# A change to a kernel

A Trainium2 kernel in Tile for eight cores. Each change is traced through the code before it is run; then its result is given, and at the end why.

## The inputs

From the reference program:

~~~python
D_MODEL = 2048
BATCH = 1
SEQ = 1024
DEPTH = 1
CHUNK = 64
D_MIX = D_MODEL
EPS = 1e-6
A_WIDTH = D_MIX // 4
A_GROUPS = 4
A_GDIM = A_WIDTH // A_GROUPS
A_BLOCK = 128
B_HEAD_DIM = 64
B_HEADS = (D_MIX // 2) // B_HEAD_DIM
B_KV_HEADS = 4
B_GQA = B_HEADS // B_KV_HEADS
B_WIDTH = B_HEADS * B_HEAD_DIM
B_KV_WIDTH = B_KV_HEADS * B_HEAD_DIM
WINDOW = 128
WIN_CHUNKS = WINDOW // CHUNK
BAND = WIN_CHUNKS * CHUNK
C_WIDTH = D_MIX - A_WIDTH - B_WIDTH
POOL_SIZES = (2, 4, 8, 16)
C_GROUPS = 4
C_GDIM = C_WIDTH // C_GROUPS
REL_BUCKETS = 32
REL_MAX_DIST = 128
IN_SIZES = (A_WIDTH, A_WIDTH, A_WIDTH,
            B_WIDTH, B_KV_WIDTH, B_KV_WIDTH, B_WIDTH,
            C_WIDTH, C_WIDTH)
D_IN = A_WIDTH * 3 + B_WIDTH * 2 + B_KV_WIDTH * 2 + C_WIDTH * 2
kernel_name = "hybrid_gmlp_swa_pool_streaming_encoder"
_drawn_inputs = setup_float32
def setup_float32(seed: int = 0) -> dict:
    key = jax.random.key(0)
    ks = jax.random.split(key, 13)
    f32 = jnp.float32
    n = lambda k, shape: jax.random.normal(k, shape, dtype=f32)
    return {
        "x": n(ks[0], (BATCH, SEQ, D_MODEL)),
        "norm_g": 1.0 + 0.1 * n(ks[1], (DEPTH, D_MODEL)),
        "w_in": n(ks[2], (DEPTH, D_MODEL, D_IN)) * D_MODEL ** -0.5,
        "a_ln_g": 1.0 + 0.1 * n(ks[3], (DEPTH, A_WIDTH)),
        "a_ln_b": 0.1 * n(ks[4], (DEPTH, A_WIDTH)),
        "a_w_s": n(ks[5], (DEPTH, A_GROUPS, A_BLOCK, A_BLOCK)) * A_BLOCK ** -0.5,
        "a_b_s": 1.0 + 0.1 * n(ks[6], (DEPTH, A_GROUPS, A_BLOCK)),
        "b_sinks": n(ks[7], (DEPTH, B_HEADS)),
        "rel_bias": 0.5 * n(ks[8], (REL_BUCKETS, B_HEADS)),
        "c_w_pool": n(ks[9], (DEPTH, C_GROUPS, C_GDIM, C_GDIM)) * C_GDIM ** -0.5,
        "c_scale": 1.0 + 0.1 * n(ks[10], (DEPTH, C_WIDTH)),
        "w_out": n(ks[11], (DEPTH, D_MIX, D_MODEL)) * D_MIX ** -0.5,
        "final_g": 1.0 + 0.1 * n(ks[12], (D_MODEL,)),
    }
def setup_float32(seed=0):
    import zlib
    import numpy as np
    out = dict(_drawn_inputs(seed))
    spreads = {}
    factors = {'a_ln_g': 3.791,
     'a_ln_b': 3.707,
     'a_b_s': 2.991,
     'b_sinks': 33.159,
     'rel_bias': 3.246,
     'c_scale': 2.752}
    for name, (base, spread) in spreads.items():
        noise = np.random.default_rng([zlib.crc32(name.encode()), seed]).standard_normal(out[name].shape)
        drawn = base * np.exp(spread * noise) if base else spread * noise
        out[name] = __import__('jax').numpy.asarray(drawn.astype(out[name].dtype))
    for name, factor in factors.items():
        out[name] = (out[name] * factor).astype(out[name].dtype)
    return out
def setup_inputs():
    return {k: jnp.asarray(v).astype(jnp.bfloat16) for k, v in setup_float32(0).items()}
~~~

## The kernel

This version passes the check below. Lines that stand in the diff are not repeated here, as marked.

~~~python
import math
import numpy as np
import ml_dtypes
from concourse import mybir, bass
from concourse.libnrt import PhysicalAddress, get_dma_mask_from_physical, logical_to_physical_core_id
bf = mybir.dt.bfloat16
f32 = mybir.dt.float32
ACTF = mybir.ActivationFunctionType
OP = mybir.AluOpType
AX = mybir.AxisListType
EPS = 1e-6
NEG = -1e30
def input_shard_spec():
    q = ("core_b", "hbm")
    return {
        "x": (None, "core_a", q),
        "norm_g": (None, q), "a_ln_g": (None, q), "a_ln_b": (None, q),
        "a_w_s": (None, q, None, None), "a_b_s": (None, q, None),
        "b_sinks": (None, q), "rel_bias": (None, q),
        "c_w_pool": (None, q, None, None), "c_scale": (None, q),
        "w_out": (None, None, q), "final_g": (q,),
    }
def _buckets(rel):
    nb = 16
    ret = (rel > 0).astype(np.int32) * nb
    n = np.abs(rel)
    me = nb // 2
    large = me + (np.log(np.maximum(n, 1).astype(np.float32) / me)
                  / np.float32(math.log(128 / me)) * (nb - me)).astype(np.int32)
    large = np.minimum(large, nb - 1)
    return (ret + np.where(n < me, n, large)).astype(np.int32)
def _tables():
    cb = np.zeros((128, 576), np.float32)
    i = np.arange(128)
    cb[i, i] = 1.0
    d = np.arange(64)
    cb[d, 128 + d] = 0.125
    cb[d, 128 + 64 + d] = 0.125
    cb[64 + d, 256 + d] = 1.0
    cb[64 + d, 256 + 64 + d] = 1.0
    m = np.arange(191)
    cb[_buckets(m - 127), 384 + m] = 1.0
    cb[32, 384 + 191] = 1.0
    pf = np.zeros((8, 32), np.float32)
    mk = np.zeros((8, 128), np.float32)
    for r in range(8):
        h, c = r // 4, r % 4
        w = 2 << c
        pf[r, 0:3] = [c >= 1, c >= 2, c >= 3]
        pf[r, 3] = 1.0 / w
        pf[r, 4] = float(h)
        t = np.arange(1, 17)
        pf[r, 8:24] = (w / np.minimum(t, w)) if h == 0 else 1.0
        if h == 0:
            mk[r, 0:64] = NEG
    return cb, pf, mk
def _peers(arm):
    base = arm.logical - arm.logical % 8
    ph = [logical_to_physical_core_id(base + r, arm.node_id_4, trn_type="TRN2") for r in range(8)]
    return arm.logical % 8, ph
def kernel(tc, ins, outs):
    nc = tc.nc
    V, S, G, T = nc.vector, nc.scalar, nc.gpsimd, nc.tensor
    out = outs[0]
    x, w_in, w_out = ins["x"], ins["w_in"], ins["w_out"]
    cb_np, pf_np, mk_np = _tables()
    cb_d = nc.inline_tensor(cb_np.astype(ml_dtypes.bfloat16), name="ctab")
    pf_d = nc.inline_tensor(pf_np, name="pftab")
    mk_d = nc.inline_tensor(mk_np.astype(ml_dtypes.bfloat16), name="mktab")
    from contextlib import ExitStack
    with ExitStack() as st:
        sb = st.enter_context(tc.sbuf_pool(name="sb", bufs=1))
        wk = st.enter_context(tc.sbuf_pool(name="wk", bufs=2))
        ps = st.enter_context(tc.psum_pool(name="ps", bufs=1))
        dr = st.enter_context(tc.tile_pool(name="dr", bufs=1, space=bass.MemoryType.DRAM))
        cb = sb.tile([128, 576], bf, name="cb")
        ident = cb[:, 0:128]
        selk = cb[:, 128:256]
        selv = cb[:, 256:384]
        oneh = cb[0:33, 384:576]
        vec = sb.tile([32, 128], bf, name="vec")
        xr = sb.tile([128, 4, 512], bf, name="xr")
        def xload(i, eng):
# ... lines 84 to 98 stand in the diff
        dstA = sb.tile([128, 3, 2, 512], bf, name="dstA")
        fin = sb.tile([128, 4, 8, 2, 129], f32, name="fin")
        ssx = sb.tile([128, 8], f32, name="ssx")
        wz = sb.tile([128, 512], bf, name="wz")
        V.memset(wz[:], 0.0)
# ... lines 104 to 121 stand in the diff
                g = r - r % 4
                for src, dst_of_slot, sem in items:
                    dsts = []
                    for k in range(4):
                        if g + k == r:
                            continue
                        pa = PhysicalAddress.from_phys(ph[g + k])
                        slot = (r - (g + k)) % 4 - 1
                        dsts.append(bass.Dst(dst_of_slot(slot), rid=pa.rid, pnc=pa.pnc, write_sem=sem.sem))
                    cc.remote_dma_fused([bass.RemoteDMATransfer(dma_engine_mask=0xFFFF, srcs=[src], dsts=dsts)])
        def gather(src, dst_of_slot, sem, acquire):
            sends([(src, dst_of_slot, sem)])
            cc.wait_inc(sem, 48, acquire=acquire)
        def wload(eng, name, j, width, start, groups=1, stride=0):
            r0 = ((pid + j) % 4) * 512
            t = sb.tile([128, 4, groups * width], bf, name=f"{name}{j}")
            for g in range(groups):
                eng.dma_start(out=t[:, :, g * width:(g + 1) * width], in_=w_in[0, bass.ds(r0, 512), bass.ds(start + g * stride, width)].rearrange("(k p) e -> p k e", p=128))
            return t
        wq, wkv, wva, wuag, wgb, wxgc = [], [], [], [], [], []
        def load1(j, eng):
            wq.append(wload(eng, "wq", j, 256, c * 256 + 1536))
            wgb.append(wload(eng, "wgb", j, 256, c * 256 + 3072))
        load1(0, nc.sync)
        load1(1, nc.scalar)
        ones1 = sb.tile([1, 128], bf, name="ones1")
        V.memset(ones1[:], 1.0)
        nhalf = sb.tile([128, 8], f32, name="nhalf")
        G.memset(nhalf[:], -0.5)
        qbd = []
        for i in range(2):
            t = sb.tile([128, 8, 128], bf, name=f"qbd{i}")
            G.memset(t[:], 0.0)
            qbd.append(t)
        EARLY = {mybir.EngineType.PE, mybir.EngineType.DVE, mybir.EngineType.Activation}
        with tc.manual_schedule(engines=EARLY):
            junk = sb.tile([128, 512], bf, name="junk")
            for b in range(4):
                S.activation(junk[:], xr[:, b, :], ACTF.Square, accum_out=ssx[:, b:b + 1])
            eps = sb.tile([128, 1], f32, name="eps")
            V.memset(eps[:], EPS)
            nc.sync.dma_start(out=cb[:, 128:576], in_=cb_d[:, 128:576])
            relb = sb.tile([33, 4], bf, name="relb")
            nc.sync.dma_start(out=relb[0:32, :], in_=ins["rel_bias"][:, :])
            nc.sync.dma_start(out=relb[32:33, :], in_=ins["b_sinks"][0:1, :])
# ... lines 167 to 174 stand in the diff
                load1(j, nc.sync)
            def wps(shape, dt, name):
                return ps.tile(shape, dt, name=name, tag="w", bufs=3)
            warm = wps([128, 512], f32, "warm")
            for i in range(9):
                T.matmul(warm[:], wz[:, 0:128], wz[:], start=True, stop=True)
            vps = wps([128, 8], bf, "vps")
            vecT = sb.tile([128, 8], f32, name="vecT")
            T.transpose(vps[:, 0:4], vec[0:4, :], ident[0:4, 0:4])
            V.tensor_copy(vecT[:, 0:4], vps[:, 0:4])
            wkeep = ps.tile([128, 256], f32, name="wkeep", tag="hal")
            for k in range(4):
                tp = wps([128, 512], bf, "tp")
                T.matmul(wkeep[:], wz[:, 0:128], wz[:, 0:256], start=True, stop=True)
                for b in range(4):
                    T.transpose(tp[:, 128 * b:128 * b + 128], xr[:, b, k * 128:(k + 1) * 128], ident)
                V.tensor_scalar(xT[:, k, :], tp[:], vecT[:, k:k + 1], None, OP.mult)
            def xpiece(k):
                return (xT[:, k], lambda s: xT[:, 4 + 4 * s + k], cc.sems[k])
            sends([xpiece(0), xpiece(1), (ssx[:], lambda s: dstX[:, s, :], cc.sems[4]), xpiece(2), xpiece(3)])
# ... lines 195 to 214 stand in the diff
                wva.append(wload(nc.sync, "wva", j, 128, c * 128 + 512))
            aw = sb.tile([128, 128], bf, name="aw")
            nc.sync.dma_start(out=aw[:], in_=ins["a_w_s"][0, 0])
            abs_ = sb.tile([1, 128], bf, name="abs_")
            nc.sync.dma_start(out=abs_[:], in_=ins["a_b_s"][0, 0:1, :])
            alb = sb.tile([128, 128], bf, name="alb")
            nc.sync.dma_start(out=alb[:], in_=ins["a_ln_b"][0:1, :].partition_broadcast(128))
            for j in range(4):
                wuag.append(wload(nc.sync, "wuag", j, 128, c * 128, 2, 1024))
            for j in range(4):
                wxgc.append(wload(nc.sync, "wxgc", j, 128, c * 128 + 4096, 2, 512))
            wpl = sb.tile([128, 128], bf, name="wpl")
            nc.sync.dma_start(out=wpl[:], in_=ins["c_w_pool"][0, 0])
            gbc = sb.tile([128, 512], bf, name="gbc")
            nc.sync.dma_start(out=gbc[:], in_=ins["final_g"][None, :].partition_broadcast(128))
            woB, woAC = [], []
            for j in range(4):
                cj = (pid + j) % 4
                t = sb.tile([128, 2, 512], bf, name=f"woB{j}")
                nc.sync.dma_start(out=t[:], in_=w_out[0, bass.ds(cj * 256 + 512, 256), :].rearrange("(k p) e -> p k e", p=128))
                woB.append(t)
            for j in range(4):
                cj = (pid + j) % 4
                t = sb.tile([128, 2, 512], bf, name=f"woAC{j}")
                nc.sync.dma_start(out=t[:, 0, :], in_=w_out[0, bass.ds(cj * 128, 128), :])
                nc.sync.dma_start(out=t[:, 1, :], in_=w_out[0, bass.ds(cj * 128 + 1536, 128), :])
                woAC.append(t)
            def acct(name):
                return ps.tile([128, 512], f32, name=name, tag="acc", bufs=4)
            aq = [acct(f"aq{i}") for i in range(2)]
            agb = [acct(f"agb{i}") for i in range(2)]
            def mm1(k, what="gq"):
                j, kk = k // 4, k % 4
                for ch, at, wt in (("g", agb, wgb), ("q", aq, wq)):
                    if ch in what:
                        for i in range(2):
                            T.matmul(at[i][:], wt[j][:, kk, 128 * i:128 * i + 128], xT[:, k, :], start=k == 0, stop=k == 15)
            for k in range(4):
                mm1(k)
            for k in (4, 8, 12):
                mm1(k)
            vp2 = wps([128, 2], bf, "vp2")
            T.transpose(vp2[:], vec2[:], ident[0:2, 0:2])
            V.tensor_copy(vecT[:, 4:6], vp2[:])
            gln = vecT[:, 4:5]
            csc = vecT[:, 5:6]
            scr = dr.tile([2, 128, 192], bf, name="scr")
            brow = sb.tile([128, 2, 192], bf, name="brow")
            sink = sb.tile([128, 2], f32, name="sink")
            for p in range(2):
                bp = wps([128, 192], f32, "bp")
                for hh in range(2):
                    T.matmul(bp[64 * hh:64 * hh + 64, :], relb[:, 2 * p + hh:2 * p + hh + 1].to_broadcast([33, 64]), oneh, start=True, stop=True)
                V.tensor_copy(brow[:, p, :], bp[:])
                V.tensor_copy(sink[:, p:p + 1], bp[:, 191:192])
            nc.scalar.dma_start(out=scr[:].rearrange("a p m -> p a m"), in_=brow[:])
            bias = sb.tile([128, 2, 128], bf, name="bias")
            sv = scr[:]
            for hh in range(2):
                src = bass.AP(sv.tensor, sv.offset + hh * 64 * 192 + 63, [[191, 64], [128 * 192, 2], [1, 128]])
                nc.scalar.dma_start(out=bias[64 * hh:64 * hh + 64, :, :], in_=src)
            for k in (5, 9, 13, 6):
                mm1(k)
            rt = sb.tile([128, 8], f32, name="rt")
            V.tensor_tensor(rt[:], ssx[:], dstX[:, 0, :], OP.add)
            V.tensor_tensor(rt[:], rt[:], dstX[:, 1, :], OP.add)
            V.tensor_tensor(rt[:], rt[:], dstX[:, 2, :], OP.add)
            V.tensor_scalar(rt[:], rt[:], 1.0 / 2048, EPS, OP.mult, OP.add)
            rtok = sb.tile([128, 8], f32, name="rtok")
# ... lines 284 to 290 stand in the diff
            rps = wps([128, 512], f32, "rps")
            for b in range(4):
                for i in range(2):
                    T.matmul(rps[:, 128 * b:128 * b + 128], rhl[:, i, b:b + 1].to_broadcast([128, 128]), ident, start=i == 0, stop=i == 1)
            S.copy(rb[:, 64:576], rps[:])
            G.tensor_scalar(rh[:], rb[:, 64:576], 0.5, None, OP.mult)
            mm1(10)
            for what in "gq":
# ... lines 299 to 310 stand in the diff
                th = wk.tile([128, 512], bf, name="th")
                S.activation(th[:], gh[:], ACTF.Tanh)
                return gh, th
            def gate2(ght, sg):
                V.scalar_tensor_tensor(sg, ght[1][:], 1.0, ght[0][:], OP.add, OP.mult)
            sgb = sb.tile([128, 2, 512], bf, name="sgb")
# ... lines 317 to 325 stand in the diff
                return s
            def softA(s, p):
                mx = wk.tile([128, 4], f32, name="mx", bufs=4)
                V.reduce_max(mx[:], s[:], AX.X)
                nm = wk.tile([128, 4], f32, name="nm", bufs=4)
                V.tensor_scalar(nm[:], mx[:], sink[:, p:p + 1], -1.0, OP.max, OP.mult)
                den = wk.tile([128, 4], f32, name="den", bufs=4)
                P = wk.tile([128, 4, 128], bf, name="P", bufs=4)
                for n in range(4):
                    S.activation(P[:, n, :], s[:, n, :], ACTF.Exp, bias=nm[:, n:n + 1], accum_out=den[:, n:n + 1])
                es = wk.tile([128, 4], f32, name="es", bufs=4)
                S.activation(es[:], nm[:], ACTF.Exp, bias=sink[:, p:p + 1])
                return P, den, es
            def softB(t, on_act=False):
                P, den, es = t
                V.tensor_tensor(den[:], den[:], es[:], OP.add)
                rd = wk.tile([128, 4], f32, name="rd")
                V.reciprocal(rd[:], den[:])
                for n in range(4):
                    if on_act:
                        S.activation(P[:, n, :], P[:, n, :], ACTF.Copy, scale=rd[:, n:n + 1])
                    else:
                        V.tensor_scalar(P[:, n, :], P[:, n, :], rd[:, n:n + 1], None, OP.mult)
            def ptrans(hf, p, t):
                pt = wps([128, 4, 128], bf, "pt")
                for n in range(4):
                    T.transpose(pt[:, n, :], t[0][:, n, :], ident)
                S.copy(PT[hf][:, :, p, :], pt[:])
            mixB = sb.tile([128, 4, 2, 128], bf, name="mixB")
            def pv(hf):
                for t2 in range(2):
                    tb = 2 * hf + t2
                    y = wps([128, 2, 2, 2, 64], f32, "y")
                    for n2 in range(2):
                        n = 2 * t2 + n2
                        T.matmul(y[:, n2].rearrange("p a b q -> p (a b q)"), vv[:, 4 * hf + n, :],
                                 PT[hf][:, n, :, :].rearrange("p a q -> p (a q)"), start=True, stop=True)
                    for hh in range(2):
                        sl = slice(64 * hh, 64 * hh + 64)
                        V.tensor_tensor(mixB[sl, tb, :, :].rearrange("p a (n q) -> p a n q", q=64),
                                        y[sl, :, :, hh, :].rearrange("p n a q -> p a n q"),
                                        sgb[sl, :, 128 * tb:128 * tb + 128].rearrange("p a (n q) -> p a n q", q=64), OP.mult)
            g0 = gate1(agb[0])
            g1 = gate1(agb[1])
            def qev(i):
                for hh in range(2):
                    sl = slice(64 * hh, 64 * hh + 64)
                    V.tensor_tensor(qbd[i][sl, :, 64 * hh:64 * hh + 64], aq[i][sl, :].rearrange("p (n q) -> p n q", q=64),
                                    rb[sl, 64:576].rearrange("p (n q) -> p n q", q=64), OP.mult)
            qev(0)
            gate2(g0, sgb[:, 0])
# ... lines 377 to 397 stand in the diff
                for k in range(lo, hi):
                    for b in range(4):
                        T.matmul(ava[:, b, :], xT[:, k, 128 * b:128 * b + 128], wva[k // 4][:, k % 4, :], start=k == 0 and b == 0, stop=k == 15, skip_group_check=True)
            vv = sb.tile([128, 8, 128], bf, name="vv")
            def vpt(hf):
                vp = wps([128, 4, 128], f32, "vp")
                for n in range(4):
                    o = 64 * (4 * hf + n)
                    T.matmul(vp[:, n, :], kv[:, o:o + 128], selv, start=True, stop=True)
                V.tensor_copy(vv[:, 4 * hf:4 * hf + 4, :], vp[:])
# ... lines 408 to 433 stand in the diff
                S.activation(vg[:, b, :], ava[:, b, :], ACTF.Gelu, scale=rtok[:, b:b + 1], accum_out=st_own[:, b:b + 1])
            for b in range(4):
                S.activation(junk[:, 0:128], vg[:, b, :], ACTF.Square, accum_out=st_own[:, 4 + b:5 + b])
# ... lines 437 to 451 stand in the diff
            V.tensor_tensor(sa[:], sa[:], dstS[:, 2, :], OP.add)
            V.tensor_scalar(sa[:], sa[:], 1.0 / 512, None, OP.mult)
            va2 = sb.tile([128, 4], f32, name="va2")
            V.tensor_tensor(va2[:], sa[:, 0:4], sa[:, 0:4], OP.mult)
            V.tensor_tensor(va2[:], sa[:, 4:8], va2[:], OP.subtract)
# ... lines 457 to 481 stand in the diff
            ptrans(1, 1, t11)
            s2 = sb.tile([128, 528], f32, name="s2", tag="sB")
            V.scalar_tensor_tensor(s2[:, 3:528], s1[:, 1:526], pf[:, 0:1], s1[:, 3:528], OP.mult, OP.add)
            s3 = sb.tile([128, 528], f32, name="s3", tag="sA")
            V.scalar_tensor_tensor(s3[:, 7:528], s2[:, 3:524], pf[:, 1:2], s2[:, 7:528], OP.mult, OP.add)
            s4 = sb.tile([128, 528], f32, name="s4", tag="sB")
            V.scalar_tensor_tensor(s4[:, 15:528], s3[:, 7:520], pf[:, 2:3], s3[:, 15:528], OP.mult, OP.add)
            V.tensor_tensor(s4[:, 16:32], s4[:, 16:32], pf[:, 8:24], OP.mult)
            pooled = sb.tile([128, 512], bf, name="pooled")
            V.scalar_tensor_tensor(pooled[:], s4[:, 16:528], pf[:, 3:4], x0[:, 16:528], OP.mult, OP.subtract)
            ug = sb.tile([128, 512], bf, name="ug")
            S.activation(ug[:], us[:], ACTF.Gelu)
            vn = sb.tile([128, 4, 128], bf, name="vn")
            nb = sb.tile([128, 4], f32, name="nb")
            V.scalar_tensor_tensor(nb[:], sa[:, 0:4], -1.0, lr[:], OP.mult, OP.mult)
            for b in range(4):
                S.activation(vn[:, b, :], vg[:, b, :], ACTF.Identity, scale=lr[:, b:b + 1], bias=nb[:, b:b + 1])
# ... lines 499 to 507 stand in the diff
            V.scalar_tensor_tensor(ych[:], yc[:], csc, g2[0][:], OP.mult, OP.mult)
            V.scalar_tensor_tensor(mixA[:, 1, :], g2[1][:], 1.0, ych[:], OP.add, OP.mult)
            gather(mixA[:, 1], lambda s: dstA[:, s, 1], cc.sems[8], [dstA[:, :, 1]])
            aga = acct("a2")
            half(aga, wuag, 128, 0, 8)
            ya = wps([128, 4, 128], f32, "ya")
            for b in range(4):
                T.matmul(ya[:, b, :], vn[:, b, :], awT[:], start=True, stop=True)
            z = sb.tile([128, 4, 128], bf, name="z")
            V.scalar_tensor_tensor(z[:], ya[:], gln, atab[:].unsqueeze(1).to_broadcast([128, 4, 128]), OP.mult, OP.add)
            zu = sb.tile([128, 512], bf, name="zu")
            V.tensor_tensor(zu[:], z[:].rearrange("p a b -> p (a b)"), ug[:], OP.mult)
            half(aga, wuag, 128, 8, 16)
            g3 = gate1(aga)
            V.tensor_tensor(zu[:], zu[:], g3[0][:], OP.mult)
            V.scalar_tensor_tensor(mixA[:, 0, :], g3[1][:], 1.0, zu[:], OP.add, OP.mult)
            gather(mixA[:, 0], lambda s: dstA[:, s, 0], cc.sems[9], [dstA[:, :, 0]])
            acc = {}
            def mmo(a, lhs, rhs, e, start, stop):
                T.matmul(a, lhs, rhs[:, e * 256:e * 256 + 256] if e is not None else rhs, start=start, stop=stop)
            def outB(tb, e=None):
                if e is None:
                    acc[tb] = acct("ao")
                a = acc[tb][:] if e is None else acc[tb][e][:]
                for j in range(4):
                    for p in range(2):
                        lhs = mixB[:, tb, p, :] if j == 0 else dstB[:, j - 1, tb, p, :]
                        mmo(a, lhs, woB[j][:, p, :], e, j == 0 and p == 0, False)
            def outA(tb, p, e=None):
                a = acc[tb][:] if e is None else acc[tb][e][:]
                tsl = slice(128 * tb, 128 * tb + 128)
                for j in range(4):
# ... lines 540 to 546 stand in the diff
                    sq, at = o[:, 0, 128:129], lambda rk: fin[:, tb, rk]
                else:
                    cs = slice(256 * e, 256 * e + 256)
                    a, xs, gs, n, o = acc[tb][e][:], xr[:, tb, cs], gbc[:, cs], 256, fin[:, tb, 0, e]
                    ob = o[:, 0:128].bitcast(bf)
                    sq, at = o[:, 128:129], lambda rk: fin[:, tb, rk, e]
                r = wk.tile([128, n], f32, name="r")
                V.tensor_tensor(r[:], a, xs, OP.add)
                S.activation(junk[:, 0:n], r[:], ACTF.Square, accum_out=sq)
                rv, gv = r[:], gs
# ... lines 557 to 585 stand in the diff
            outA(0, 1)
            outA(0, 0)
            done(0)
# ... lines 589 to 600 stand in the diff
            for e in range(2):
                outB(3, e)
# ... lines 603 to 607 stand in the diff
~~~

## The check

Each version is built for the chip and then run in the instruction-level simulator with its race detector on. The run must end, and the outputs must be finite and agree with the reference within bounds. A version can fail by a data race, a semaphore race, a deadlock, NaN or inf, wrong values, a read of memory that it has not written, or a refusal by the build. The simulator fills memory that was never written with NaN and refuses most reads of bytes that still belong to an earlier tile. Tile gives a tile its slot at its first write; tiles of one tag take their slots in the order in which the code first writes them, while other ready work may be reordered; a deadlock over slots is found when the kernel is built.

## Change 1, to the kernel above

~~~diff
--- before.py
+++ after.py
@@ -84,15 +84,14 @@
             eng.dma_start(out=xr[:, :, 256 * i:256 * i + 256], in_=x[0, :, 256 * i:256 * i + 256].rearrange("(t p) d -> p t d", p=128))
         xload(0, nc.sync)
         nc.scalar.dma_start(out=cb[:, 0:128], in_=cb_d[:, 0:128])
-        nc.scalar.dma_start(out=vec[0:4, :], in_=ins["norm_g"][0].rearrange("(k p) -> k p", p=128))
+        nc.sync.dma_start(out=vec[0:4, :], in_=ins["norm_g"][0].rearrange("(k p) -> k p", p=128))
         xload(1, nc.sync)
         pid = nc.partition_id()
         pid_sp = nc.sync.partition_id()
         c = pid % 4
         xT = sb.tile([128, 16, 512], bf, name="xT")
-        hx = sb.tile([128, 4, 64], bf, name="hx")
-        halo = sb.tile([128, 16, 64], bf, name="halo")
-        rth = sb.tile([128, 1], f32, name="rth")
+        kv = sb.tile([128, 576], bf, name="kv")
+        x0 = sb.tile([128, 528], f32, name="x0")
         dstX = sb.tile([128, 3, 8], f32, name="dstX")
         dstS = sb.tile([128, 3, 8], f32, name="dstS")
         dstB = sb.tile([128, 3, 4, 2, 128], bf, name="dstB")
@@ -104,18 +103,12 @@
         V.memset(ssx[:], 0.0)
         wjunk = sb.tile([128, 8], bf, name="wjunk")
         S.activation(wjunk[:], wz[:, 0:8], ACTF.Gelu)
-        V.memset(fin[:, 0], 0.0)
-        V.memset(fin[:, 1, 0:4], 0.0)
-        V.memset(rth[:], 0.0)
-        G.memset(halo[:], 0.0)
-        G.memset(fin[:, 2], 0.0)
-        G.memset(fin[:, 3, 0:2], 0.0)
-        for t in (fin[:, 1, 4:8], fin[:, 3, 2:5], fin[:, 3, 5:8]):
-            t = t.rearrange("p a b c -> p (a b c)")
-            S.activation(t, wz[:, 0:1].to_broadcast([128, t.shape[1]]), ACTF.Copy)
+        G.memset(kv[:, 0:64], 0.0)
+        G.memset(x0[:, 0:16], 0.0)
+        G.memset(fin[:, 0, 1, 0, 0:1], 0.0)
         cc = st.enter_context(tc.collective(
             replica_groups=[list(range(8))],
-            shared_outs=[xT[:, 4:16], halo[:], rth[:], dstX[:], dstS[:], dstB[:], dstA[:], fin[:]], sems=17))
+            shared_outs=[xT[:, 4:16], kv[:, 0:64], x0[:, 0:16], dstX[:], dstS[:], dstB[:], dstA[:], fin[:, 0, 1, 0, 0:1]], sems=20))
         def sends(items):
             for arm in tc.SwitchCoreId([mybir.EngineType.Pool], n=256):
                 r, ph = _peers(arm)
@@ -167,8 +160,8 @@
             vec2 = sb.tile([2, 128], bf, name="vec2")
             nc.sync.dma_start(out=vec2[0:1, :], in_=ins["a_ln_g"][0:1, :])
             nc.sync.dma_start(out=vec2[1:2, :], in_=ins["c_scale"][0:1, :])
-            mk = sb.tile([1, 128], bf, name="mk")
-            nc.sync.dma_start(out=mk[:], in_=mk_d[bass.ds(pid, 1), :])
+            mk = sb.tile([128, 128], bf, name="mk")
+            nc.sync.dma_start(out=mk[:], in_=mk_d[bass.ds(pid, 1), :].partition_broadcast(128))
             pf = sb.tile([128, 32], f32, name="pf")
             nc.sync.dma_start(out=pf[:], in_=pf_d[bass.ds(pid, 1), :].partition_broadcast(128))
             for j in range(2, 4):
@@ -195,20 +188,24 @@
             for k in range(4):
                 cc.wait_inc(cc.sems[k], 48, acquire=[xT[:, 4 + k], xT[:, 8 + k], xT[:, 12 + k]])
             cc.wait_inc(cc.sems[4], 48, acquire=[dstX[:]])
-            def to_die1(src, dst_at, sem, targets):
+            V.memset(fin[:, :, 0, :, 128:129], 0.0)
+            for tb in range(4):
+                t = fin[:, tb, 1:8].rearrange("p a b c -> p (a b c)")
+                if tb < 2:
+                    V.memset(t, 0.0)
+                else:
+                    S.activation(t, wz[:, 0:1].to_broadcast([128, t.shape[1]]), ACTF.Copy)
+            def to_die1(src, dst, sem):
                 for arm in tc.SwitchCoreId([mybir.EngineType.Pool], n=256):
                     r, ph = _peers(arm)
                     if r >= 4:
-                        cc.wait_inc(sem, 8 * (4 if len(targets(0)) == 4 else 1), acquire=[dst_at(None)])
+                        cc.wait_inc(sem, 8, acquire=[dst])
                         continue
-                    for k in targets(r):
-                        pa = PhysicalAddress.from_phys(ph[4 + k])
-                        m = get_dma_mask_from_physical(ph[r], ph[4 + k])
-                        assert bin(m).count("1") == 8
-                        cc.remote_dma_fused([bass.RemoteDMATransfer(dma_engine_mask=m, srcs=[src], dsts=[
-                            bass.Dst(dst_at((r - k) % 4), rid=pa.rid, pnc=pa.pnc, write_sem=sem.sem)])])
-            G.tensor_copy(hx[:], xT[:, 0:4, 448:512])
-            to_die1(hx[:], lambda j: halo[:] if j is None else halo[:, 4 * j:4 * j + 4], cc.sems[15], lambda r: range(4))
+                    pa = PhysicalAddress.from_phys(ph[4 + r])
+                    m = get_dma_mask_from_physical(ph[r], ph[4 + r])
+                    assert bin(m).count("1") == 8
+                    cc.remote_dma_fused([bass.RemoteDMATransfer(dma_engine_mask=m, srcs=[src], dsts=[
+                        bass.Dst(dst, rid=pa.rid, pnc=pa.pnc, write_sem=sem.sem)])])
             for j in range(4):
                 wkv.append(wload(nc.sync, "wkv", j, 64, c * 64 + 2560, 2, 256))
             for j in range(4):
@@ -284,7 +281,6 @@
             G.tensor_tensor(rtok[:], rt[:], nhalf[:], OP.pow)
             rb = sb.tile([128, 576], f32, name="rb")
             rh = sb.tile([128, 512], f32, name="rh")
-            to_die1(rtok[:, 3:4], lambda j: rth[:], cc.sems[16], lambda r: [r])
             rhl = sb.tile([128, 2, 8], bf, name="rhl")
             V.tensor_copy(rhl[:, 0, :], rtok[:])
             V.tensor_tensor(rhl[:, 1, :], rtok[:], rhl[:, 0, :], OP.subtract)
@@ -299,12 +295,10 @@
                 for k in (14, 7, 11, 15):
                     mm1(k, what)
         with tc.manual_schedule(engines=EARLY):
-            def half(a, wt, off, lo, hi, extra=None):
+            def half(a, wt, off, lo, hi):
                 for k in range(lo, hi):
                     w = wt[k // 4][:, k % 4, off:off + 128]
                     T.matmul(a[:], w, xT[:, k, :], start=k == 0, stop=k == 15)
-                    if extra is not None:
-                        T.matmul(extra[:], w, halo[:, k, 48:64], start=k == 0, stop=k == 15)
             def gate1(a):
                 gh = wk.tile([128, 512], bf, name="gh")
                 V.tensor_tensor(gh[:], a[:], rh[:], OP.mult)
@@ -317,9 +311,10 @@
             PT = [sb.tile([128, 4, 2, 128], bf, name=f"PT{hf}") for hf in range(2)]
             def logits(hf, p):
                 s = wps([128, 4, 128], f32, "s")
-                T.matmul(s[:], ident, bias[:, p, :].unsqueeze(1).to_broadcast([128, 4, 128]), start=True, stop=False, skip_group_check=True)
-                if hf == 0:
-                    T.matmul(s[:, 0, :], ones1[:], mk[:], start=False, stop=False, skip_group_check=True)
+                o = 1 - hf
+                if o:
+                    T.matmul(s[:, 0, :], ident, bias0[:, p, :], start=True, stop=False, skip_group_check=True)
+                T.matmul(s[:, o:], ident, bias[:, p, :].unsqueeze(1).to_broadcast([128, 4 - o, 128]), start=not o, stop=False, skip_group_check=True)
                 for n in range(4):
                     cn = 4 * hf + n
                     T.matmul(s[:, n, :], qbd[p][:, cn, :], k2[:, 64 * cn:64 * cn + 128], start=False, stop=n == 3, skip_group_check=True)
@@ -377,21 +372,17 @@
             qev(1)
             gate2(g1, sgb[:, 1])
             akv = acct("a2")
-            hkv = ps.tile([128, 64], f32, name="hkv", tag="hal")
             for k in range(16):
-                w = wkv[k // 4][:, k % 4, :]
-                T.matmul(akv[:], w, xT[:, k, :], start=k == 0, stop=k == 15)
-                T.matmul(hkv[:], w, halo[:, k, :], start=k == 0, stop=k == 15)
-            rh2 = sb.tile([128, 2], bf, name="rh2")
-            V.tensor_copy(rh2[:, 0:1], rth[:])
-            V.tensor_tensor(rh2[:, 1:2], rth[:], rh2[:, 0:1], OP.subtract)
-            rps2 = wps([128, 64], f32, "rps2")
-            for i in range(2):
-                T.matmul(rps2[:], rh2[64:128, i:i + 1].to_broadcast([64, 128]), ident[64:128, 64:128], start=i == 0, stop=i == 1)
-            S.copy(rb[:, 0:64], rps2[:])
-            kv = sb.tile([128, 576], bf, name="kv")
-            V.tensor_tensor(kv[:, 0:64], hkv[:], rb[:, 0:64], OP.mult)
+                T.matmul(akv[:], wkv[k // 4][:, k % 4, :], xT[:, k, :], start=k == 0, stop=k == 15)
             V.tensor_tensor(kv[:, 64:576], akv[:], rb[:, 64:576], OP.mult)
+            to_die1(kv[:, 512:576], kv[:, 0:64], cc.sems[18])
+            bias0 = sb.tile([128, 2, 128], bf, name="bias0")
+            V.tensor_tensor(bias0[:], bias[:], mk[:].unsqueeze(1).to_broadcast([128, 2, 128]), OP.add)
+            awp = wps([128, 128], bf, "awp")
+            T.transpose(awp[:], aw[:], ident)
+            awT = sb.tile([128, 128], bf, name="awT")
+            V.tensor_copy(awT[:], awp[:])
+            V.memset(awT[64:128, 0:64], 0.0)
             ava_ = acct("a2")
             ava = ava_[:].rearrange("p (b e) -> p b e", b=4)
             def va(lo, hi):
@@ -408,26 +399,19 @@
             va(0, 8)
             k2 = sb.tile([128, 576], bf, name="k2")
             kp = wps([128, 512], f32, "kp")
-            T.matmul(kp[:], selk, kv[:, 0:512], start=True, stop=True)
-            S.copy(k2[:, 0:512], kp[:])
-            kp2 = wps([128, 64], f32, "kp2")
-            T.matmul(kp2[:], selk, kv[:, 512:576], start=True, stop=True)
-            S.copy(k2[:, 512:576], kp2[:])
-            vpt(0)
-            va(8, 11)
+            T.matmul(kp[:], selk, kv[:, 64:576], start=True, stop=True)
+            S.copy(k2[:, 64:576], kp[:])
             vpt(1)
-            awp = wps([128, 128], bf, "awp")
-            T.transpose(awp[:], aw[:], ident)
-            awT = sb.tile([128, 128], bf, name="awT")
-            V.tensor_copy(awT[:], awp[:])
-            V.memset(awT[64:128, 0:64], 0.0)
-            va(11, 14)
             tab = wps([128, 128], f32, "tab")
             T.matmul(tab[:], alb[:], awT[:], start=True, stop=False)
             T.matmul(tab[:], ones1[:], abs_[:], start=False, stop=True)
             atab = sb.tile([128, 128], f32, name="atab")
             V.tensor_copy(atab[:], tab[:])
-            va(14, 16)
+            va(8, 16)
+            kp2 = wps([128, 64], f32, "kp2")
+            T.matmul(kp2[:], selk, kv[:, 0:64], start=True, stop=True)
+            S.copy(k2[:, 0:64], kp2[:])
+            vpt(0)
             vg = sb.tile([128, 4, 128], bf, name="vg")
             st_own = sb.tile([128, 8], f32, name="st_own")
             for b in range(4):
@@ -437,15 +421,17 @@
             gather(st_own[:], lambda s: dstS[:, s, :], cc.sems[5], [dstS[:]])
             s00 = logits(0, 0)
             t00 = softA(s00, 0)
-            au = acct("a2")
-            half(au, wuag, 0, 0, 8)
+            axc = acct("a2")
+            half(axc, wxgc, 0, 0, 8)
             s01 = logits(0, 1)
             t01 = softA(s01, 1)
             softB(t00)
-            half(au, wuag, 0, 8, 16)
+            half(axc, wxgc, 0, 8, 16)
             s10 = logits(1, 0)
+            V.tensor_tensor(x0[:, 16:528], axc[:], rb[:, 64:576], OP.mult)
             t10 = softA(s10, 0)
             softB(t01)
+            to_die1(x0[:, 512:528], x0[:, 0:16], cc.sems[19])
             sa = sb.tile([128, 8], f32, name="sa")
             V.tensor_tensor(sa[:], st_own[:], dstS[:, 0, :], OP.add)
             V.tensor_tensor(sa[:], sa[:], dstS[:, 1, :], OP.add)
@@ -457,25 +443,21 @@
             V.tensor_scalar(va2[:], va2[:], 0.0, EPS, OP.max, OP.add)
             lr = sb.tile([128, 4], f32, name="lr")
             G.tensor_tensor(lr[:], va2[:], nhalf[:, 0:4], OP.pow)
-            us = sb.tile([128, 512], bf, name="us")
-            V.tensor_tensor(us[:], au[:], rb[:, 64:576], OP.mult)
-            hxc = ps.tile([128, 16], f32, name="hxc", tag="hal")
-            axc = acct("a2")
-            half(axc, wxgc, 0, 0, 8, hxc)
+            s1 = sb.tile([128, 528], f32, name="s1", tag="sA")
+            G.tensor_tensor(s1[:, 1:528], x0[:, 1:528], x0[:, 0:527], OP.add)
+            au = acct("a2")
+            half(au, wuag, 0, 0, 8)
             ptrans(0, 0, t00)
             ptrans(0, 1, t01)
             s11 = logits(1, 1)
             t11 = softA(s11, 1)
             softB(t10, True)
-            half(axc, wxgc, 0, 8, 16, hxc)
-            x0 = sb.tile([128, 528], f32, name="x0")
-            V.scalar_tensor_tensor(x0[:, 0:16], hxc[:], pf[:, 4:5], rb[:, 48:64], OP.mult, OP.mult)
-            V.tensor_tensor(x0[:, 16:528], axc[:], rb[:, 64:576], OP.mult)
+            half(au, wuag, 0, 8, 16)
+            us = sb.tile([128, 512], bf, name="us")
+            V.tensor_tensor(us[:], au[:], rb[:, 64:576], OP.mult)
             pv(0)
             gather(mixB[:, 0:2], lambda s: dstB[:, s, 0:2], cc.sems[6], [dstB[:, :, 0:2]])
             softB(t11, True)
-            s1 = sb.tile([128, 528], f32, name="s1", tag="sA")
-            G.tensor_tensor(s1[:, 1:528], x0[:, 1:528], x0[:, 0:527], OP.add)
             agc = acct("a2")
             half(agc, wxgc, 128, 0, 8)
             ptrans(1, 0, t10)
@@ -499,9 +481,9 @@
             half(agc, wxgc, 128, 8, 12)
             pv(1)
             gather(mixB[:, 2:4], lambda s: dstB[:, s, 2:4], cc.sems[7], [dstB[:, :, 2:4]])
+            half(agc, wxgc, 128, 12, 16)
             yc = wps([128, 512], f32, "yc")
             T.matmul(yc[:], wpl[:], pooled[:], start=True, stop=True)
-            half(agc, wxgc, 128, 12, 16)
             mixA = sb.tile([128, 2, 512], bf, name="mixA")
             g2 = gate1(agc)
             ych = sb.tile([128, 512], bf, name="ych")
@@ -540,7 +522,6 @@
                     lhs = mixA[:, p, tsl] if j == 0 else dstA[:, j - 1, p, tsl]
                     mmo(a, lhs, woAC[j][:, p, :], e, False, j == 3 and p == 0)
             def done(tb, e=None):
-                sem = cc.sems[10 + tb + (1 if e else 0)]
                 if e is None:
                     a, xs, gs, n, o = acc[tb][:], xr[:, tb, :], gbc[:], 512, fin[:, tb, 0]
                     ob = o[:, :, 0:128].bitcast(bf)
@@ -557,29 +538,30 @@
                 if e is None:
                     rv, gv = rv.rearrange("p (a b) -> p a b", a=2), gv.rearrange("p (a b) -> p a b", a=2)
                 V.tensor_tensor(ob, rv, gv, OP.mult)
+                times = 1 if e is None else 2
                 for arm in tc.SwitchCoreId([mybir.EngineType.Pool], n=256):
                     rk, ph = _peers(arm)
                     if rk == 0:
-                        cc.wait_inc(sem, 3 * 16 + 4 * 8, acquire=[fin[:, tb, 1:8] if e is None else fin[:, tb, 1:8, e]])
+                        if e != 0:
+                            cc.wait_inc(cc.sems[10 + 2 * tb], times * 3 * 16, acquire=[fin[:, tb, 1:4]])
+                            cc.wait_inc(cc.sems[11 + 2 * tb], times * 4 * 8, acquire=[fin[:, tb, 4:8]])
                         continue
                     pa = PhysicalAddress.from_phys(ph[0])
                     m = get_dma_mask_from_physical(ph[rk], ph[0])
                     cc.remote_dma_fused([bass.RemoteDMATransfer(
                         dma_engine_mask=m, srcs=[o],
-                        dsts=[bass.Dst(at(rk), rid=pa.rid, pnc=pa.pnc, write_sem=sem.sem)])])
-            def tail(tb, on_act):
-                fs = wk.tile([128, 2], f32, name="fs")
-                V.tensor_reduce(fs[:], fin[:, tb, :, :, 128:129].rearrange("p (h c) a o -> p h (c a o)", h=2), AX.X, OP.add)
+                        dsts=[bass.Dst(at(rk), rid=pa.rid, pnc=pa.pnc, write_sem=cc.sems[10 + 2 * tb + rk // 4].sem)])])
+            def tail(tb, hh):
+                fs = wk.tile([128, 1], f32, name="fs", bufs=4)
+                f = fin[:, tb, 4 * hh:4 * hh + 4]
+                V.tensor_reduce(fs[:], f[:, :, :, 128:129].rearrange("p c a o -> p (c a o)"), AX.X, OP.add)
                 S.activation(fs[:], fs[:], ACTF.Sqrt, scale=1.0 / 2048, bias=eps[:])
                 V.reciprocal(fs[:], fs[:])
-                for hh in range(2):
-                    y = fin[:, tb, 4 * hh:4 * hh + 4, :, 0:128].rearrange("p c a e -> p (c a) e").bitcast(bf)
-                    if hh and on_act:
-                        S.activation(y, y, ACTF.Copy, scale=fs[:, hh:hh + 1])
-                    else:
-                        V.tensor_scalar(y, y, fs[:, hh:hh + 1], None, OP.mult)
-                    with tc.If(pid_sp == 0):
-                        nc.sync.dma_start(out=out[0, 512 * hh + 128 * tb:512 * hh + 128 * tb + 128, :].rearrange("p (a b) -> p a b", a=8), in_=y)
+                y = f[:, :, :, 0:128].rearrange("p c a e -> p (c a) e").bitcast(bf)
+                V.tensor_scalar(y, y, fs[:], None, OP.mult)
+                with tc.If(pid_sp == 0):
+                    t0 = 512 * hh + 128 * tb
+                    nc.sync.dma_start(out=out[0, t0:t0 + 128, :].rearrange("p (a b) -> p a b", a=8), in_=y)
             S.activation(wjunk[:], wz[:, 0:8], ACTF.Sqrt)
             outB(0)
             outB(1)
@@ -589,12 +571,14 @@
             outA(1, 1)
             outA(1, 0)
             done(1)
+            tail(0, 0)
+            tail(0, 1)
+            tail(1, 0)
             outB(2)
-            tail(0, True)
             outA(2, 1)
             outA(2, 0)
             done(2)
-            tail(1, True)
+            tail(1, 1)
             acc[3] = [acct(f"ao3{e}") for e in range(2)]
             for e in range(2):
                 acc[3][e] = acc[3][e][:, 0:256]
@@ -603,5 +587,8 @@
                 outA(3, 1, e)
                 outA(3, 0, e)
                 done(3, e)
-            tail(2, False)
-            tail(3, False)
+                if e == 0:
+                    tail(2, 0)
+            tail(2, 1)
+            tail(3, 0)
+            tail(3, 1)
~~~

### Trace

1. Hunks in order.
- Top: the `vec` load moves to the sync queue. `hx`, `halo`, `rth` go; `kv` [128,576] and `x0` [128,528] are made early.
- Fill: the full zeroing of `fin` goes. Pool memsets `kv[:,0:64]`, `x0[:,0:16]` and one element of `fin`; `shared_outs` lists these; `sems=20`.
- `mk` becomes [128,128], broadcast by DMA.
- `fin` is zeroed after the x waits; `to_die1` becomes one send per core pair.
- The `rtok` send and the `extra` halo matmuls go.
- `logits` seeds block 0 from `bias0`.
- `hkv` and `rps2` go; `kv` is sent on `sems[18]`; `bias0` is added; `awT` moves up.
- `k2` and `vpt` are reordered; `axc` precedes `au`; `x0` is sent on `sems[19]`; `s1` and `yc` move.
- `done` uses sems 10+2tb and 11+2tb; `tail` is split by half.

2. Semaphore indices. Used: 0–3, 4, 5, 6, 7, 8, 9, then `10 + 2 * tb + rk // 4`, which runs from 10 to 17, then 18 and 19. That is 20 names for `sems=20`, without overlap.

3. Counts in `done`. For tb=0, ranks 1–3 add 16 each to sem 10, and the wait is 48. Ranks 4–7 add 8 each to sem 11, and the wait is 32. For tb=3 there are two calls per rank: sem 16 ends at 96 and sem 17 at 64. Could the wait pass on a partial set? Rank 0 skips e=0 and at e=1 waits for `2*3*16` = 96 and `2*4*8` = 64, which are the full totals, so no early set of increments can meet them. The old sum 3*16+4*8 confirms the per-sender amounts.

4. `to_die1`. Core r<4 sends to `ph[4 + r]` with eight engines, and core 4+r waits for 8. One sender per semaphore makes the count exact. Core r and core 4+r share c, so they hold the same channels. `kv[:,512:576]` holds tokens 448–511 and lands in columns 0–63, just before the local tokens at 64. `x0[:,512:528]` holds tokens 496–511 and lands in columns 0–15. Both sources are already scaled by the sender's own `rb`, so `rth` is not needed.

5. Are the landing bytes written before a read on the first half? `G.memset(kv[:, 0:64], 0.0)` and `G.memset(x0[:, 0:16], 0.0)` cover cores 0–3. Old `x0` was multiplied by `pf[:,4]`, zero there, so zeros agree. On cores 4–7 the wait acquires the same bytes, and `kp2`, `vpt(0)` and `s1` come after it. The other local writes go to columns 64 and 16 upward, disjoint from the remote writes. No race.

6. Removed names. `rb[:,0:64]` is no longer written. The printed readers use `rb[:, 64:576]` or `rb[sl, 64:576]`, and the reader `rb[:, 48:64]` is removed. `halo`, `rth`, `hx`, `hkv` and `hxc` have no printed reader left.

7. `logits`. For hf=0, o=1: `s[:,0,:]` is written with start=True, then `s[:,1:]` with `start=not o` = False. Does the second add onto stale data? The tile is 4*128*4 = 2048 bytes, one bank. The Trainium skill's PSUM page says a first matmul clears the bits of the whole bank over the quadrants written, and that a later one overwrites where the bit is clear. All 128 partitions are written, so blocks 1–3 overwrite. Only the q·k matmuls accumulate next. For hf=1, o=0 and one start covers everything. Closed.

8. `bias0`. `bias[:]` [128,2,128] plus `mk` broadcast on the middle dim: both SBUF, both starting at partition 0. On h=0, columns 0–63 become about -1e30 in bf16, which is finite; exp gives 0. The row maximum comes from unmasked keys and the sink. On h=1 mk is 0. `bias0` is written before the first call, `logits(0, 0)`.

9. `k2` and `vv`. `kp` reads `kv[:,64:576]` into `k2[:,64:576]`. `vpt(1)` has o = 256, 320, 384, 448 and reads up to 575, nothing from the halo. `vpt(0)` starts at o=0 and follows `kp2`. Every column of `k2` is written before `logits`.

10. PSUM slots: w 3, acc 4, hal 1 make 8 banks; `wkeep` keeps hal. In acc, `agb` and `aq` are all read by `gate1` and `qev` before `akv`. Then come `akv`, `ava`, `axc`, `au`; `agc` needs a slot, and `akv` was read by the `kv` multiply earlier. `aga` follows the reads of `ava`. `ao` tiles follow the `x0` and `us` multiplies. In w, `s00`, `s01`, `s10` fill three slots; `pt` needs `s00` released, whose readers are in `softA(s00)`, ahead in the order. No cycle.

11. Does a wait on Pool close a cycle across cores? Cores 0–3 wait for no data from cores 4–7 before the output stage. The `kv` send needs local matmuls only. The `st_own` send needs `S.copy(k2[:, 0:64], ...)` ahead of it on ScalarE, which needs the `kv` wait, earlier in the program. The `x0` multiply needs no `dstS`; `sa` comes after it. In `done` only rank 0 calls `cc.wait_inc`, and the others only send. No cycle.

12. `s1` to `s4`. `s1` reads `x0[:,0:528]`, and `s2` reads `s1` from column 1. sA and sB keep their order: s1, s2, s3, s4. `yc` after `half(agc, wxgc, 128, 12, 16)` only changes order on TensorE.

13. `fin`. One element is memset before the collective; the rest is zeroed later by VectorE and ScalarE. Can a remote write reach core 0 before its own zeroing? Ranks 1–3 send `done(0)` after `outB(0)`, which reads `dstB` pieces, one from core 0. Core 0 sends `mixB` after VectorE wrote it, later in VectorE's order than its memsets. ScalarE's fills for tb 2 and 3 precede `S.copy(rb[:, 64:576], rps[:])`, which `kv` and hence `mixB` need. Ranks 4–7: core 4 waits for `kv` from core 0, and cores 5–7 need core 4's `mixB` pieces, computed after that. Every sender is ordered after the zeroing through semaphores.

14. Is `fin` fully written for the readers? Slots 1–7 by the fills, column 128 of slot 0 by `V.memset(fin[:, :, 0, :, 128:129], 0.0)`, data of slot 0 by `done`. For a full-width tb, `sq` is `o[:,0,128:129]` and the second one stays 0, so the reduction is right. On other cores zero sums give sqrt(eps), finite.

15. `tail(tb, 0)` covers slots 0–3, sem 10+2tb; `tail(tb, 1)` covers slots 4–7, sem 11+2tb. The acquires `1:4` and `4:8` match. `tail(3, ·)` follows `done(3, 1)`. `fs` is [128,1] and used as `fs[:]`. Rows `512*hh + 128*tb` match the old ones.

16. Does listing only one element of `fin` in `shared_outs` matter? The library's lines behind the collective are not printed. The address is fixed by the early memset, and step 13 orders the bytes. The element itself is rewritten by VectorE after it was shared, which the same chain orders before any peer write.

17. Space: 2 KiB of `halo` and more goes, `bias0` adds 512 bytes. No growth.

18. No fault was found. The riskiest new access is the peers' writes into `fin` beside core 0's late fills; the line that closes it is `lhs = mixB[:, tb, p, :] if j == 0 else dstB[:, j - 1, tb, p, :]`, since the sends wait on data made after the fills. The partial `shared_outs` leaves some doubt. The forecast is a pass.

Verdict before the run: it passes the check (chance of passing: 77 in 100).

### Result

The version passed the check.

## Why change 1 passed

A near version read memory that it had not written, or went out of bounds:

~~~text
concourse.bass_interp.WorkerFailure: Worker process crashed during simulation: 2 (exit code 1), 3 (exit code 1), 4 (exit code 1), 5 (exit code 1), 6 (exit code 1), 8 (exit code 1)
Worker 2 raised RuntimeError: Attempt to read data for sbuf tensor fin_128 (id: 16) accessed memory that's partially uninitialized
(The other workers' errors are in this exception's `raised`, and on stderr.)
~~~

From that version to this one:

~~~diff
--- before.py
+++ after.py
@@ -189,4 +189,5 @@
                 cc.wait_inc(cc.sems[k], 48, acquire=[xT[:, 4 + k], xT[:, 8 + k], xT[:, 12 + k]])
             cc.wait_inc(cc.sems[4], 48, acquire=[dstX[:]])
+            V.memset(fin[:, :, 0, :, 128:129], 0.0)
             for tb in range(4):
                 t = fin[:, tb, 1:8].rearrange("p a b c -> p (a b c)")
~~~

The change drops the full fills of `fin`, such as `V.memset(fin[:, 0], 0.0)`, so each byte read later needs another writer. The fills over `fin[:, tb, 1:8]` leave slot 0 out. `done` writes columns 0 to 127 of slot 0, and at full width only one of its two sums: `sq, at = o[:, 0, 128:129], lambda rk: fin[:, tb, rk]`. For tb 0, 1 and 2, `fin[:, tb, 0, 1, 128:129]` therefore has no writer except `V.memset(fin[:, :, 0, :, 128:129], 0.0)`. For tb 3 the two calls with `e` write both sums.

Two reads cover that column: the remote send with `srcs=[o]`, where `o` is `fin[:, tb, 0]`, and `V.tensor_reduce` in `tail`.

The near version differs by that memset alone, and its message says `fin_128` was read "partially uninitialized". The message names no instruction; likely it was the first send or the first `tail` on slot 0. The rule, that memory must be written before it is read, comes from the check's text. With the memset the spare sum is 0 and adds nothing. VectorE executes it in its own order ahead of `done`.

On a chip. No chip run of this version is shown, and a pass in the simulator leaves that open.

The trace in hindsight. The forecast was right. Step 14 decided it: it names slot 0's column 128, the memset that writes it and the second sum that stays 0. It omits the send's read of the same bytes. Step 13 is false in "the rest is zeroed later": columns 0 to 127 of slot 0 are never zeroed, so step 1's "`fin` is zeroed after the x waits" is too wide as well; step 14 lists the writers correctly. Step 11 is false in "The `kv` send needs local matmuls only": those matmuls read `xT` pieces sent by the other three cores of the group, and `rb` needs their sums in `dstX`. Its "wait on Pool" is loose, since `cc.wait_inc` as called here executes nothing and holds no engine; this core's later uses of the acquired bytes wait, Pool's `s1` add among them. Its finding of no cycle stands, because those pieces come from the same four cores and are sent before any halo is needed. Step 18 ranked the peers' writes beside the late fills above this column. The pass settles the doubt about the one-element `shared_outs` for the simulator only.

To carry over. When a full clear of a buffer is replaced by partial fills, list every column that a later send or reduction reads and name its writer, including spare accumulator columns that only one of two code paths fills.
